# A change to a kernel

A Trainium2 kernel in raw Bass. Each change is traced through the code before it is run; then its result is given, and at the end why.

## The inputs

From the reference program:

~~~python
D_MODEL = 1024
BATCH = 1
SEQ = 1024
DEPTH = 2
DEC_BATCH = 8
DEC_SEQ = 4
PAST_LEN = 2048
PAGE_SIZE = 128
N_A_LAYERS = DEPTH // 2
N_B_LAYERS = DEPTH - N_A_LAYERS
SSM_GROUP = 16
SSM_GROUPS = D_MODEL // SSM_GROUP
SSM_STATE = 64
DT_MIN = 1e-3
DT_MAX = 1e-1
HEAD_DIM = 64
HEADS_PER_BRANCH = D_MODEL // HEAD_DIM
KV_HEADS_PER_BRANCH = 4
Q_PER_KV = HEADS_PER_BRANCH // KV_HEADS_PER_BRANCH
BRANCHES = ((128, 1), (512, 4), (2048, 16))
N_BRANCH = len(BRANCHES)
Q_WIDTH = N_BRANCH * HEADS_PER_BRANCH * HEAD_DIM
KV_WIDTH = N_BRANCH * 2 * KV_HEADS_PER_BRANCH * HEAD_DIM
ATTN_OUT = HEADS_PER_BRANCH * HEAD_DIM
D_FF = 4 * D_MODEL
ROPE_THETA = 10000.0
NORM_EPS = 1e-6
MAX_Q_BLOCK = 128
kernel_name = "yoco_s5_dilated_swa_decode_step"
~~~

The reference program's inputs, by name, type and shape:

~~~text
x_prompt: float32 [1, 1024, 1024]
x_sample: float32 [8, 4, 1024]
cache_kv_w128: float32 [8, 128, 2, 4, 64]
cache_kv_w512: float32 [8, 512, 2, 4, 64]
cache_kv_w2048: float32 [8, 2048, 2, 4, 64]
state_ssm_re: float32 [1, 8, 64, 64]
state_ssm_im: float32 [1, 8, 64, 64]
norm_mix: float32 [2, 1024]
norm_ffn: float32 [2, 1024]
ssm_a_re: float32 [1, 64, 64]
ssm_a_im: float32 [1, 64, 64]
ssm_log_dt: float32 [1, 64]
ssm_b_re: float32 [1, 64, 64, 16]
ssm_b_im: float32 [1, 64, 64, 16]
ssm_c_re: float32 [1, 64, 16, 64]
ssm_c_im: float32 [1, 64, 16, 64]
ssm_d: float32 [1, 1024]
w_glu: float32 [1, 1024, 2048]
kv_norm: float32 [1024]
w_kv: float32 [1024, 1536]
w_q: float32 [1, 1024, 3072]
w_o: float32 [1, 1024, 1024]
w_up: float32 [2, 1024, 4096]
w_down: float32 [2, 4096, 1024]
final_norm: float32 [1024]
~~~

## The kernel

This version passes the check below. Parts that the changes do not touch are left out, as marked.

~~~python
import concourse.bass as bass
from concourse import mybir
from contextlib import ExitStack
F32 = mybir.dt.float32
F32R = mybir.dt.float32r
ACT = mybir.ActivationFunctionType
ALU = mybir.AluOpType
AX = mybir.AxisListType
D = 1024
SEQ = 1024
NS, TS = 8, 4
NSMP = NS * TS
NT = SEQ + NSMP
KT = D // 128
TG, TW = 3, NT // 3
G, PST, GC = 64, 64, 16
NQ = G // 2
L = 8
NCH = SEQ // L
# ... lines 20 to 27 left out
RS_AT = H_AT + KT * NT * 4
# ... lines 29 to 33 left out
HIDL_AT = HIDH_AT + 4 * NT * 4
RAW_AT = HIDL_AT + 4 * NT * 4
WH_AT = RAW_AT + 2 * 8192
WL_AT = WH_AT + 2 * 8192
TOP_AT = WL_AT + 2 * 8192
# ... lines 39 to 61 left out
        self.ps = ctx.enter_context(nc.psum_tensor("PS", [128, 8, 512], F32))
# ... lines 63 to 80 left out
    def at(self, name, shape, dt, offset):
        return self.nc.alloc_sbuf_tensor_at(name, shape, dt, offset=self.base + offset)
    def dram(self, name, shape):
        return self.nc.dram_tensor(name, shape, F32).ap()
class Ahead:
# ... lines 86 to 89 left out
    def load(self, sp, slot=None):
        for at, dst, src in self.loads:
            if slot is None or at == slot:
                sp.dma_start(dst, src).then_inc(self.w_in[at], 16)
    def hi(self, act, slot=None):
        for s in range(2) if slot is None else (slot,):
            act.wait_ge(self.w_in[s], self.per_slot)
            self.nc.scalar.activation(self.m.wh[:, s, :], self.m.raw[:, s, :], ACT.Copy).then_inc(self.w_hi, 1)
    def lo(self, dve, slot=None):
        for s in range(2) if slot is None else (slot,):
            dve.wait_ge(self.w_hi, s + 1)
            self.nc.vector.tensor_tensor(self.m.wl[:, s, :], self.m.raw[:, s, :], f32(self.m.wh[:, s, :]),
                                         ALU.subtract).then_inc(self.w_lo, 1)
# ... lines 103 to 105 left out
class Norm:
    def __init__(self, nc, m, gain, at, frees=0, sums=0):
# ... lines 108 to 110 left out
        self.x_free, self.x_hi, self.x_lo, self.squared, self.gathered, self.parts, self.summed, self.mean, self.final = m.norm_signals
# ... lines 112 to 116 left out
    def hi(self, act, k):
        scale = 1.0 if self.gain is None else self.m.gain[:, self.gain, k:k + 1]
        self.nc.scalar.activation(self.m.xh[:, k, :], self.m.h[:, k, :], ACT.Copy, scale=scale).then_inc(self.x_hi, 1)
    def lo(self, dve, k):
        m = self.m
        dve.wait_ge(self.x_hi, self.at8 + k + 1)
        if self.gain is None:
            ins = self.nc.vector.tensor_tensor(m.xl[:, k, :], m.h[:, k, :], f32(m.xh[:, k, :]), ALU.subtract)
        else:
            ins = self.nc.vector.scalar_tensor_tensor(out=m.xl[:, k, :], in0=m.h[:, k, :], scalar=m.gain[:, self.gain, k:k + 1],
                                                      in1=f32(m.xh[:, k, :]), op0=ALU.mult, op1=ALU.subtract)
        ins.then_inc(self.x_lo, 1)
# ... lines 129 to 141 left out
    def split_sum(self, dve):
# ... lines 143 to 145 left out
        self.nc.vector.tensor_tensor(self.sqr[:, 1, :], self.sq[:, 1, :], f32(self.sqr[:, 0, :]), ALU.subtract).then_inc(self.parts, 1)
    def sum_up(self, pe, outs):
        pe.wait_ge(self.parts, self.at2 + 2)
        for out, lo in outs:
# ... lines 150 to 152 left out
        mm.then_inc(self.summed, 1)
# ... lines 154 to 176 left out
def mlp_phase(nc, m, block, phase, ahead, norm, free, w_up, w_down, tail):
# ... lines 178 to 180 left out
    sig = Signals(m, phase)
# ... lines 182 to 186 left out
    def load(sp, c, j):
        raw = m.raw[:, j % 2, :]
        if j < 2:
            src = up_v[:, :, bass.ds(c * 512 + 256 * j, 256)]
            dst = raw.rearrange("p (k n) -> p k n", k=KT)
        else:
            src = down_v[:, bass.ds(c * 4, 4), 512 * (j - 2):512 * (j - 1)]
            dst = raw.rearrange("p (k n) -> p k n", k=4)
        sp.dma_start(dst, src).then_inc(w_in[j % 2], 16)
# ... lines 196 to 208 left out
    def _(act):
        def split_hi(c, j):
            act.wait_ge(w_in[j % 2], 16 * (2 * c + j // 2) + 16)
            nc.scalar.activation(m.wh[:, j % 2, :], m.raw[:, j % 2, :], ACT.Copy).then_inc(w_hi, 1)
        def body(c):
            for j in range(4):
                if j < 2:
                    for i in (2 * j, 2 * j + 1):
# ... lines 217 to 221 left out
                        nc.scalar.activation(m.hidh[:, i, :], m.tmp[:, 1, :], ACT.Copy).then_inc(hid_hi, 1)
# ... lines 223 to 230 left out
    def _(dve):
        def split_lo(c, j):
            dve.wait_ge(w_hi, 4 * c + j + 1)
            nc.vector.tensor_tensor(m.wl[:, j % 2, :], m.raw[:, j % 2, :], f32(m.wh[:, j % 2, :]),
                                    ALU.subtract).then_inc(w_lo, 1)
        def mean(part):
            dve.wait_ge(norm.summed, norm.sums + part + 1)
# ... lines 238 to 244 left out
        def body(c):
            first = isinstance(c, int) and c == 0
            for j in range(4):
                if j < 2:
                    for i in (2 * j, 2 * j + 1):
# ... lines 250 to 255 left out
                        nc.vector.tensor_tensor(m.hidl[:, i, :], m.tmp[:, 1, :], f32(m.hidh[:, i, :]),
                                                ALU.subtract).then_inc(hid_lo, 1)
# ... lines 258 to 334 left out
    sig = Signals(m, phase)
# ... lines 336 to 338 left out
def mix_product_phase(nc, m, block, phase, w, gated, ahead, norm, w_next, before=None, ready=None):
    NB = KT if gated else KT // 2
    sig = Signals(m, phase)
# ... lines 342 to 370 left out
    def _(act):
        def split_hi(b2, s):
            act.wait_ge(w_in[s], per_load * b2 + per_load)
            nc.scalar.activation(m.wh[:, s, :], m.raw[:, s, :], ACT.Copy).then_inc(w_hi, 1)
# ... lines 375 to 400 left out
    def _(dve):
        def split_lo(n, s):
            dve.wait_ge(w_hi, n + 1)
            nc.vector.tensor_tensor(m.wl[:, s, :], m.raw[:, s, :], f32(m.wh[:, s, :]),
                                    ALU.subtract).then_inc(w_lo, 1)
# ... lines 406 to 472 left out
XR_AT = TOP_AT + 4192
GS_AT = XR_AT + 6144
PW_AT = RS_AT
CRI_AT = PW_AT + 2 * 9 * NQ * 4
LAM_AT = CRI_AT + 2 * NQ * GC * 4
SX_AT = LAM_AT + 4 * NQ * 4
WT_AT = SX_AT + 2 * NS * NQ * 4
RSQ_AT = WT_AT + 4 * L * GC * 4
UC = NCH + 2 * NS
SEG = 8
NSEG = NCH // SEG
# ... lines 484 to 487 left out
class S5Mem:
    def __init__(self, m):
        at = m.at
        self.xt = at("XT", [128, L, D], F32, U2_AT)
        self.e = at("E", [128, NQ, 2, 128], F32, EY_AT)
        self.t = at("T", [128, G, 128], F32, EY_AT)
        self.y1 = at("Y1", [128, KT, L, 128], F32, EY_AT)
        self.ur = at("UR", [128, G, L, GC], F32, W_AT)
        self.w = at("W", [128, NQ, 2, L, GC], F32, W_AT)
        self.dgm = [at("DGM0", [32, NQ // 2, GC], F32, XH_AT), at("DGM1", [32, NQ // 2, GC], F32, XL_AT)]
        self.urs = at("URS", [NS, (G + 2) * TS * GC], F32, XS_AT)
# ... lines 499 to 505 stand in the diff
        self.cst = at("CST", [128, 2, 8, PST], F32, XS_AT + 16896)
        self.braw = at("BRAW", [128, 2, NQ, GC], F32, XS_AT + 20992)
        self.arow = at("AROW", [NQ, 3, 128], F32, XS_AT + 25088)
        self.dgr = at("DGR", [NQ, 2, 32], F32, XS_AT + 26624)
        self.ldt = at("LDT", [NQ, 2], F32, XS_AT + 26880)
        self.h0r = at("H0R", [128, 2, 2, 128], F32, XS_AT + 27136)
        self.grow = at("GROW", [1, 2, NQ * GC], F32, XS_AT + 29184)
        self.grows = at("GROWS", [48, 128], F32, XS_AT + 33280)
        self.xr = [at("XR", [128, 2, 512], F32, XR_AT), at("XR2", [128, 2, 512], F32, RAW_AT + 12288)]
        self.pt = at("PT", [128, 2, SEG, NQ], F32, XR_AT + 4096)
        self.strow = at("STROW", [128, 6, 128], F32, XR_AT)
        self.gs = at("GS", [128, KT, NSMP], F32, GS_AT)
        self.pw = at("PW", [128, 2, 9, NQ], F32, PW_AT)
        self.cri = at("CRI", [128, 2, NQ, GC], F32, CRI_AT)
        self.lam = at("LAM", [128, 2, 2, NQ], F32, LAM_AT)
        self.sx = at("SX", [128, 2, NS, NQ], F32, SX_AT)
# ... lines 522 to 531 stand in the diff
        self.pa = at("PA", [128, 1024], F32, H_AT + 12288)
        self.pb = at("PB", [128, 1024], F32, H_AT + 16384)
        self.bb = at("BB", [128, 2, NQ, GC], F32, H_AT + 20480)
        self.junk = at("JUNK", [128, 2, D], F32, H_AT + 24576)
        self.one = at("ONE", [1, 64], F32, H_AT + 32768)
        self.dgmask = at("DGMASK", [32, GC], F32, H_AT + 33024)
    def xr_of(self, u):
        return self.xr[u % 4 // 2][:, u % 2]
    def states(self, lo):
        return self.xs[:, lo:lo + NCH].rearrange("p (s i) a q -> p s i a q", i=SEG)
    def u2v(self):
        return self.u2[:, 0:G * UC].rearrange("p (g j) -> p g j", j=UC)
    def u2_of(self, g, lo, n):
        return self.u2[:, UC * g + lo:UC * g + lo + n]
def bc(ap, axis, n):
    v = ap.unsqueeze(axis)
    shape = list(v.shape)
    shape[axis] = n
    return v.to_broadcast(shape)
class S5:
    def __init__(self, nc, m, s):
        sig = Signals(m, "s5")
# ... lines 554 to 559 left out
        self.sq_smp, self.local, self.carried, self.k_out = (sig(n) for n in ("sq_smp", "local", "carried", "k_out"))
        self.squared, self.rs_step, self.root, self.u_rows, self.u_smp, self.u_zero, self.b_zero = (
            sig(n) for n in ("squared", "rs_step", "root", "u_rows", "u_smp", "u_zero", "b_zero"))
        self.u_turned, self.u_kept, self.s_turned, self.us_kept, self.et_ready, self.et_turned, self.e_kept = (
            sig(n) for n in ("u_turned", "u_kept", "s_turned", "us_kept", "et_ready", "et_turned", "e_kept"))
        self.inc_done, self.inc_kept, self.w_ready, self.t_zero = (sig(n) for n in ("inc_done", "inc_kept", "w_ready", "t_zero"))
        self.xr_in = [sig(f"xr_in{b}") for b in range(4)]
# ... lines 567 to 572 stand in the diff
        pe.wait_ge(self.gelu, 2 * k + 2)
        if k:
            pe.wait_ge(self.x_lo, k)
        else:
            pe.wait_ge(self.st_kept, 1)
        for t in range(L):
            mm = self.nc.tensor.transpose(self.m.ps[:, 6 + t // 4, 128 * (t % 4):128 * (t % 4) + 128], self.s.y1[:, k, t, :], self.m.ident[:])
        mm.then_inc(self.y_turned, 1)
def s5_phase(nc, m, block, s, f, a, outs, ahead):
    ps = m.ps
    S = lambda i: s.scr[:, i, :]
# ... lines 584 to 589 stand in the diff
        return 128 if unit(u)[0] < L else NSMP
    def set_of(x):
# ... lines 592 to 597 stand in the diff
        for i, n in enumerate(("re", "im")):
            sp.dma_start(s.arow[:, i, :], a["ssm_a_" + n][0].rearrange("(q r) p -> q (r p)", r=2)).then_inc(f.row_in, 16)
        sp.dma_start(s.ldt[:], a["ssm_log_dt"][0].rearrange("(q r) -> q r", r=2)).then_inc(f.row_in, 16)
        for i, n in enumerate(("ssm_d", "norm_mix")):
            sp.dma_start(s.dgr[:, i, :], a[n][0].rearrange("(q x) -> q x", x=32)).then_inc(f.row_in, 16)
        sp.dma_start(s.sxt[:], a["x_sample"]).then_inc(f.smp_in, 16)
        for t in range(L):
            sp.dma_start(s.xt[:, t, :], xp[:, t, :]).then_inc(f.x_in[t // 2], 16)
        sp.wait_ge(f.t_zero, 1)
        sp.wait_ge(f.k_kept, 4)
# ... lines 608 to 619 stand in the diff
            sp.dma_start(outs[8 + i].rearrange("a b (q r) p -> (a b q) (r p)", r=2), s.strow[0:NQ, i, :]).then_inc(f.st_out, 16)
            ov = outs[10 + i].rearrange("a n (q r) p -> (a n q) (r p)", r=2)
            for j in range(2):
                sp.dma_start(ov[128 * j:128 * j + 128, :], s.strow[:, 2 + 2 * i + j, :]).then_inc(f.st_out, 16)
        sp.wait_ge(f.st_out, 96)
    @block.gpsimd
    def _(pool):
        pool.dma_start(s.grow[:], a["norm_mix"][0:1].rearrange("l (q r c) -> l r q c", r=2, c=GC)).then_inc(f.g_in, 16)
        for i, n in enumerate(("re", "im")):
            pool.dma_start(s.braw[:, i], a["ssm_b_" + n][0].rearrange("(q r) p c -> (r p) q c", r=2)).then_inc(f.b_in, 16)
        for i, n in enumerate(("re", "im")):
            pool.dma_start(s.cst[:, i], a["ssm_c_" + n][0].rearrange("(b g) c p -> (g c) b p", g=8)).then_inc(f.c_in, 16)
        for i, n in enumerate(("re", "im")):
            hv = a["state_ssm_" + n][0].rearrange("n (q r) p -> (n q) (r p)", r=2)
            pool.dma_start(s.h0r[:, i], hv.rearrange("(j x) y -> x j y", j=2)).then_inc(f.h_in, 16)
        for i, n in enumerate(("norm_mix", "norm_ffn")):
# ... lines 636 to 638 left out
        step = Chain(pool, f.rs_step)
        for x in range(2):
            rs = s.rsq[:, :, set_of(x)]
            if x == 0:
                pool.wait_ge(f.sq_smp, TS)
            else:
                pool.wait_ge(f.squared, L)
# ... lines 646 to 651 left out
        pool.wait_ge(f.u_smp, TS)
        nc.gpsimd.memset(s.bblk[:], 0.0).then_inc(f.b_zero, 1)
        pool.wait_ge(f.b_zero, 1)
        pool.wait_ge(f.u_rows, L)
# ... lines 656 to 658 left out
        def load_x(u):
            t, half = unit(u)
            src = xp[:, t, :] if t < L else xs_rows
            pool.dma_start(s.xr_of(u)[0:h_rows(u), :], src[:, 512 * half:512 * half + 512]).then_inc(f.xr_in[u % 4], 16)
# ... lines 663 to 666 left out
        nc.gpsimd.memset(s.t[:], 0.0).then_inc(f.t_zero, 1)
        pool.wait_ge(f.t_zero, 1)
# ... lines 669 to 677 left out
        ins.then_inc(f.s_state, 1)
        for u in range(4, UNITS):
            pool.wait_ge(f.h_turned, u - 3)
            load_x(u)
    @block.scalar
    def _(act):
        def square(t):
# ... lines 685 to 689 left out
            nc.scalar.activation(s.junk[:, t % 2], s.xt[:, t, :], ACT.Square, accum_out=s.rsq[:, 0, TS + t:TS + t + 1]).then_inc(f.squared, 1)
# ... lines 691 to 702 left out
        def scale_rows(lo, n):
            for t in range(lo, lo + n):
                nc.scalar.activation(s.ur[:, :, t, :], s.xt[:, t, :].rearrange("p (g c) -> p g c", c=GC), ACT.Copy,
                                     scale=s.rsq[:, 1, TS + t:TS + t + 1]).then_inc(f.u_rows, 1)
        def keep_e(ch):
            act.wait_ge(f.et_turned, ch + 1)
            nc.scalar.activation(s.e[:, 4 * ch:4 * ch + 4].rearrange("p q i s -> p (q i s)"), bank4(6, 2), ACT.Copy).then_inc(f.e_kept, 1)
        def keep_u(b):
            act.wait_ge(f.u_turned, b + 1)
            nc.scalar.activation(s.u2v()[:, 4 * b:4 * b + 4, 0:NCH], ps[:, b % 4, :].rearrange("p (g j) -> p g j", j=NCH),
                                 ACT.Copy).then_inc(f.u_kept, 1)
        def keep_sample():
# ... lines 715 to 719 left out
            nc.scalar.activation(s.u2v()[0:64, G - 1, NCH + NS:UC], ps[0:64, 5, 0:NS], ACT.Copy).then_inc(f.us_kept, 1)
        def keep_increments(p):
# ... lines 722 to 725 left out
            nc.scalar.activation(s.sx[:, :, :, 2 * p:2 * p + 2].rearrange("p i n q -> p n i q"), v[:, NCH:NCH + NS],
                                 ACT.Copy).then_inc(f.inc_kept, 1)
# ... lines 728 to 737 left out
        for t in range(4, L):
            square(t)
        act.wait_ge(f.c_t, 1)
        for r, half in enumerate((slice(0, 64), slice(64, 128))):
            for i in range(2):
                src = ps[half, 2 + 2 * i:4 + 2 * i, :].rearrange("p b (q r c) -> p (b q) r c", r=2, c=GC)[:, :, r, :]
                nc.scalar.activation(s.cri[half, i], src, ACT.Copy, scale=-1.0 if i else 1.0).then_inc(f.c_kept, 1)
        act.wait_ge(f.h_t, 1)
        nc.scalar.activation(s.h0[:].rearrange("p i n q -> p (i n q)"), ps[:, 1, :], ACT.Copy)
        nc.scalar.activation(m.gain[:].rearrange("p a k -> p (a k)")[:, 0:48], ps[:, 7, 0:48], ACT.Copy).then_inc(f.c_kept, 1)
# ... lines 748 to 757 left out
        act.wait_ge(f.u_rows, L)
# ... lines 759 to 763 left out
                keep_sample()
        for p in range(16):
            keep_increments(p)
        for b in range(4):
# ... lines 768 to 785 stand in the diff
                                 ACT.Gelu_apprx_tanh).then_inc(f.ys_rows, 1)
        act.wait_ge(f.ys_turned, 1)
        nc.scalar.activation(s.gs[:].rearrange("p k (n t) -> p k t n", t=TS),
                             bank4(6, 2).rearrange("p (k t x) -> p k t x", k=KT, t=TS)[:, :, :, 0:NS], ACT.Copy).then_inc(f.ys_kept, 1)
# ... lines 790 to 803 stand in the diff
                nc.scalar.activation(m.xh[:, k - 1, 0:SEQ], bank4(6, 2), ACT.Copy).then_inc(f.x_hi, 1)
    @block.vector
    def _(dve):
        step = Chain(dve, f.step_v)
        nc.vector.memset(m.eps[:], EPS)
        nc.vector.memset(s.one[:], 1.0)
        nc.vector.memset(s.rsq[:, 0, 0:TS], 1.0).then_inc(f.set0, 1)
# ... lines 811 to 813 left out
        nc.vector.memset(s.pw[:, 0, 0, :], 1.0)
        nc.vector.memset(s.pw[:, 1, 0, :], 0.0)
        nc.vector.memset(s.urs[:, 0:TS * GC], 0.0)
        nc.vector.memset(s.urs[:, (G + 1) * TS * GC:(G + 2) * TS * GC], 0.0)
        dve.wait_ge(f.row_in, 80)
        nc.vector.tensor_copy(s.arow[:, 2, :].rearrange("q (r p) -> q r p", r=2), bc(s.ldt[:], 2, PST))
        nc.vector.tensor_tensor(s.dgr[:, 0, :], s.dgr[:, 0, :], s.dgr[:, 1, :], ALU.mult).then_inc(f.dt_row, 1)
        dve.wait_ge(f.ident_in, 16)
        nc.vector.tensor_tensor(s.dgmask[:], m.ident[0:32, 0:GC], m.ident[0:32, GC:2 * GC], ALU.add).then_inc(f.set0, 1)
# ... lines 823 to 829 left out
        src = S(6)
        for part in PI_PARTS:
            step(nc.vector.scalar_tensor_tensor(out=S(7), in0=S(10), scalar=-part, in1=src, op0=ALU.mult, op1=ALU.add))
            src = S(7)
        step(nc.vector.tensor_scalar(S(7), S(7), PI_MAX, -PI_MAX, ALU.min, ALU.max))
        dve.wait_ge(f.set0, 4)
        for i in range(2):
            nc.vector.tensor_tensor(s.dgm[i][:], bc(s.dgmask[:], 1, NQ // 2), bc(ps[0:32, 0, 96 + 16 * i:112 + 16 * i], 2, GC), ALU.mult)
# ... lines 838 to 873 left out
        def powers(p, lo, n):
            pr, pi = p[:, 0, lo:lo + n, :], p[:, 1, lo:lo + n, :]
# ... lines 876 to 885 left out
        def make_e(ch):
            qs = slice(4 * ch, 4 * ch + 4)
# ... lines 888 to 903 left out
        for r in range(2):
            half = slice(64 * r, 64 * r + 64)
            nc.vector.tensor_copy(s.bblk[half, :, :, 16 * r:16 * r + 16], s.bb[half].rearrange("p i q c -> p q i c")).then_inc(f.params, 1)
        dve.wait_ge(f.c_kept, 5)
        dve.wait_ge(f.u_turned, 16)
        for ch in range(4):
            qs = slice(8 * ch, 8 * ch + 8)
            v = lambda ap: ap[:].rearrange("p (q t c) -> p q t c", q=8, t=L)
            pv = [bc(s.pw[:, i, 1:9, qs].rearrange("p t q -> p q t"), 3, GC) for i in range(2)]
            cr, nci = (bc(s.cri[:, i, qs, :], 2, L) for i in range(2))
# ... lines 914 to 926 left out
        for n in (1, 2, 4):
            powers(s.pt, 0, n)
        for i in range(2):
            nc.vector.tensor_copy(s.lam_seg[:, 0, i], s.pt[:, 0, SEG - 1, :])
        nc.vector.tensor_copy(s.lam_seg[:, 1, 0], s.pt[:, 1, SEG - 1, :])
        step(nc.vector.tensor_scalar(s.lam_seg[:, 1, 1], s.pt[:, 1, SEG - 1, :], -1.0, None, ALU.mult))
# ... lines 933 to 935 left out
        after, tt = s.states(1), s.xtmp
        for i in range(1, SEG):
            x = bc(after[:, :, i - 1].rearrange("p s a q -> p s (a q)"), 2, 2)
            lam = bc(s.lam[:].rearrange("p b a q -> p b (a q)"), 1, NSEG)
            step(nc.vector.tensor_tensor(tt[:].rearrange("p s b a q -> p s b (a q)"), lam, x, ALU.mult))
            step(nc.vector.tensor_tensor(after[:, :, i], after[:, :, i], tt[:, :, 0], ALU.add))
            ins = nc.vector.tensor_tensor(after[:, :, i], after[:, :, i], tt[:, :, 1, ::-1], ALU.add)
            if i < SEG - 1:
# ... lines 944 to 946 left out
        dve.wait_ge(f.s_state, 1)
        for j in range(SEG, NCH, SEG):
            step(nc.vector.tensor_tensor(s.ct[:], s.lam_seg[:], bc(s.xs[:, j], 1, 2), ALU.mult))
            step(nc.vector.tensor_tensor(s.xs[:, j + SEG], s.xs[:, j + SEG], s.ct[:, 0], ALU.add))
            ins = nc.vector.tensor_tensor(s.xs[:, j + SEG], s.xs[:, j + SEG], s.ct[:, 1, ::-1], ALU.add)
            if j < NCH - SEG:
                step(ins)
        ins.then_inc(f.carried, 1)
        def keep_states():
            dve.wait_ge(f.st_t, 1)
            dve.wait_ge(f.h_kept, UNITS)
            nc.vector.tensor_copy(s.strow[0:NQ, 0:2, :].rearrange("p i n -> p (i n)"), ps[0:NQ, 6, 0:256])
            nc.vector.tensor_copy(s.strow[:, 2:6, :].rearrange("p i n -> p (i n)"), ps[:, 7, :]).then_inc(f.st_kept, 1)
        def low(k):
# ... lines 961 to 992 stand in the diff
        tr = nc.tensor.transpose
        pe.wait_ge(f.ident_in, 16)
        pe.wait_ge(f.dt_row, 1)
        for i in range(3):
# ... lines 997 to 1026 left out
        def turn_u(b):
            if b == 0:
                pe.wait_ge(f.u_rows, L)
# ... lines 1030 to 1034 left out
        def turn_sample():
            pe.wait_ge(f.u_smp, TS)
# ... lines 1037 to 1065 left out
        for b in range(4):
            pe.wait_ge(f.w_ready, b + 1)
            if b >= 2:
                pe.wait_ge(f.k_kept, b - 1)
            for mq in range(2 * b, 2 * b + 2):
                col = 128 * (mq % 2)
                out = [ps[32 * x:32 * x + 32, 4 + b % 2, col:col + 128] for x in range(4)]
                for i in range(2):
                    for x in range(4):
                        q = 4 * mq + x
                        nc.tensor.matmul(out[x][:, 0:GC], s.bblk[:, q, i, :], s.cri[:, i, q, :], start=(i == 0), stop=False)
                for x in range(4):
                    q = 4 * mq + x
                    nc.tensor.matmul(out[x][:, 0:GC], m.ident[0:32, 0:32], s.dgm[q // 16][:, q % 16, :], start=False, stop=True)
                for i in range(2):
                    for x in range(4):
                        q = 4 * mq + x
                        mm = nc.tensor.matmul(out[x][:, GC:128], s.bblk[:, q, i, :], s.w[:, q, i, 0:L - 1, :].rearrange("p t c -> p (t c)"),
                                              start=(i == 0), stop=(i == 1))
            mm.then_inc(f.k_done, 1)
        def sample_out(k, x, r, n):
            return ps[32 * x:32 * x + n, 6 + r, 64 * k:64 * k + 64]
        def turn_x(u):
            n = h_rows(u)
            pe.wait_ge(f.xr_in[u % 4], 16 * (u // 4 + 1))
            if u >= 4:
                pe.wait_ge(f.h_kept, u - 3)
            else:
                pe.wait_ge(f.inc_kept, NQ // 2)
            for k in range(4):
# ... lines 1096 to 1110 stand in the diff
                    g = 8 * k + 2 * x + r
                    nc.tensor.matmul(sample_out(k, x, r, 32), s.u2_of(g, NCH + NS, 32), s.t[:, g, 0:64], start=(k == 0), stop=False)
        for k in range(KT):
            for i in range(2):
                for r in range(2):
                    for x in range(4):
                        half, q = slice(64 * r, 64 * r + 64), 4 * k + x
                        mm = nc.tensor.matmul(sample_out(k, x, r, NS), s.h0[half, i, :, q], s.w[half, q, i, 0:TS, :].rearrange("p t c -> p (t c)"),
# ... lines 1119 to 1125 stand in the diff
        for k in range(KT):
            for t in range(TS):
                for x in range(4):
                    rows = slice(32 * x, 32 * x + 32)
                    c = 128 * (k % 4) + 32 * t
                    mm = nc.tensor.matmul(ps[rows, 6 + k // 4, c:c + 32], s.ysr[rows, k, t, :], m.ident[rows, rows],
                                          start=True, stop=True)
        mm.then_inc(f.ys_turned, 1)
        pe.wait_ge(f.carried, 1)
        pe.wait_ge(f.s_state, 1)
        pe.wait_ge(f.ys_kept, 1)
        for i in range(2):
            tr(ps[0:NQ, 6, 128 * i:128 * i + 128], s.xs[:, NCH, i, :], m.ident[:])
            for j in range(2):
                mm = tr(ps[:, 7, 128 * (2 * i + j):128 * (2 * i + j) + 128],
                        s.sx[:, i, 4 * j:4 * j + 4, :].rearrange("p n q -> p (n q)"), m.ident[:])
# ... lines 1142 to 1158 stand in the diff
N_GR, N_STEPS = 12, 96
CHUNKS = ((0, 384), (384, 384), (768, NT - 768))
KIND = ("kv", "kv", "kv", "q0", "q0", "q0", "vt", "q1", "q1", "q1", "kt", "st")
class AttnMem:
    def __init__(self, m):
        at = m.at
# ... lines 1165 to 1178 left out
        self.raw = at("ARAW", [128, 2, KT, 128], F32, RAW_AT)
        self.wh = at("AWH", [128, 2, KT, 128], F32R, RAW_AT + 8192)
        self.wl = at("AWL", [128, 2, KT, 128], F32R, RAW_AT + 16384)
        self.rope = at("ROPE", [128, 2, NT], F32, RAW_AT + 24576)
        self.qa = at("QA", [128, 2, NT], F32, RAW_AT + 33024)
        self.qb0 = at("QB0", [128, NT], F32, RAW_AT + 41472)
        self.rsv = at("RSV", [128, NT], F32, RAW_AT + 45696)
        self.qs = at("QS", [128, 3, 8, NSMP], F32, TOP_AT + 768)
# ... lines 1187 to 1190 left out
        self.cc = at("CC", [128, 10, NTT, 4], F32, TOP_AT + 9728)
# ... lines 1192 to 1214 left out
        self.cr = at("CR", [64, 512], F32R, SMALL_AT + 1536)
# ... lines 1216 to 1255 left out
class ColTiles:
# ... lines 1257 to 1277 left out
    def hi(self, act, c):
        act.wait_ge(self.w_g, c + 1)
        self.nc.scalar.activation(self.s.wh[:, c % 2], self.s.raw[:, c % 2], ACT.Copy).then_inc(self.w_hi, 1)
    def lo(self, dve, c):
        dve.wait_ge(self.w_hi, c + 1)
        self.nc.vector.tensor_tensor(self.s.wl[:, c % 2], self.s.raw[:, c % 2], f32(self.s.wh[:, c % 2]),
                                     ALU.subtract).then_inc(self.w_lo, 1)
# ... lines 1285 to 1315 left out
class Mixing:
# ... lines 1317 to 1319 left out
        sig = Signals(m, "mi")
# ... lines 1321 to 1323 left out
        self.ex, self.exd, self.step, self.made, self.turned, self.kept = (sig(n) for n in ("ex", "exd", "step", "made", "turned", "kept"))
# ... lines 1325 to 1334 left out
    def load_maxima(self, eng, g, sem):
# ... lines 1336 to 1339 left out
        for r in range(8):
            src = s.mld[g].rearrange("(r i) b t c -> r b t i c", r=8)[r, 0]
            eng.dma_start(s.ml3[:, 0, r].rearrange("p x h -> p (x h)"), src).then_inc(sem, 16)
            src = s.mld[g].rearrange("(e i) b (q h) c -> e b q h i c", e=2, h=2)[r // 4, 1, r % 4]
            eng.dma_start(s.ml3[:, 1, r].rearrange("p x h -> p (x h)"), src).then_inc(sem, 16)
# ... lines 1345 to 1366 left out
    def part(self, g, b, x):
        return self.s.ml[:, g, 2, :, x, :] if b == 2 else self.s.ml3[:, b, :, x, :]
    def dve_maxima(self, dve, g):
        nc, cc = self.nc, self.s.cc
# ... lines 1371 to 1374 left out
        step = Chain(dve, self.step, 6 * g)
# ... lines 1376 to 1380 left out
    def act_exp(self, act, g):
        act.wait_ge(self.ex, g + 1)
        self.nc.scalar.activation(self.s.cc[:, 4:7], self.s.cc[:, 1:4], ACT.Exp).then_inc(self.exd, 1)
    def dve_weights(self, dve, g):
        nc, cc = self.nc, self.s.cc
        dve.wait_ge(self.exd, g + 1)
        step = Chain(dve, self.step, 6 * g + 2)
# ... lines 1388 to 1401 left out
    def act_keep(self, act, g, src):
        if g:
            act.wait_ge(self.ct_out, 16 * g)
        self.nc.scalar.activation(self.s.ct[:], src, ACT.Copy).then_inc(self.kept, 1)
# ... lines 1406 to 1427 left out
    def act_rows(self, act, g):
# ... lines 1429 to 1431 left out
        self.nc.scalar.activation(self.s.cr[:], self.s.cr_raw[:], ACT.Copy).then_inc(self.row_hi, 1)
# ... lines 1433 to 1442 left out
    def dve_rows(self, dve, g):
# ... lines 1444 to 1447 left out
        self.nc.vector.scalar_tensor_tensor(out=s.cr[:], in0=f32(s.cr[:]), scalar=s.low_rows[:, 0:1], in1=s.cr_raw[:], op0=ALU.mult, op1=ALU.add).then_inc(self.rows, 1)
# ... lines 1449 to 1514 left out
        elif x in (14, 15, 19):
            self.dve_weigh(dve, w, (14, 15, 19).index(x))
        elif x in (16, 20):
            self.dve_add(dve, w, (x - 12) // 4)
        elif x in (23, 24, 28):
            self.dve_weigh(dve, w + 1, (23, 24, 28).index(x))
        elif x in (25, 29):
            self.dve_add(dve, w + 1, (x - 21) // 4)
class SampleKeys:
    def __init__(self, nc, m, s):
        sig = Signals(m, "sk")
# ... lines 1526 to 1542 left out
        ps = self.m.ps
# ... lines 1544 to 1558 left out
    def keep_act(self, act, c):
        act.wait_ge(self.turned, c + 1)
        dst, src = self.place(c)
        self.nc.scalar.activation(dst, src, ACT.Copy).then_inc(self.kept[0], 1)
    def keep_dve(self, dve, c):
        dve.wait_ge(self.turned, c + 1)
        dst, src = self.place(c)
        self.nc.vector.tensor_copy(dst, src).then_inc(self.kept[1], 1)
# ... lines 1567 to 1577 left out
def attention_phase(nc, m, block, s, a, outs, w, norm, mlp, mix, keys_s):
    ps = m.ps
# ... lines 1580 to 1590 left out
    sig = Signals(m, "at")
# ... lines 1592 to 1629 left out
    def _(pool):
        def kv_out(n, kind):
# ... lines 1632 to 1635 left out
            if kind == "vt":
                pool.wait_ge(kept, N_IT * n + 7)
                for t in kept_tiles(b):
                    for dst, part in tile_rows(outs[2 + b][0][:, 1].rearrange("t h e -> t (h e)")[:, e], b, t, first):
                        pool.dma_start(dst, s.v[part, n % 3, t, :]).then_inc(v_st, 16)
            elif kind == "kt":
                pool.wait_ge(kept, N_IT * n + 11)
                for i, t in enumerate(kept_tiles(b)):
                    for dst, part in tile_rows(outs[2 + b][0][:, 0].rearrange("t h e -> t (h e)")[:, e], b, t, first):
                        pool.dma_start(dst, s.kout[part, i, :]).then_inc(k_st, 16)
# ... lines 1646 to 1677 left out
    def _(act):
        def keep(i):
# ... lines 1680 to 1682 left out
            if kind == "vt":
# ... lines 1684 to 1686 left out
                nc.scalar.activation(s.v[:, n % 3].rearrange("p t e -> p (t e)"), ps[:, i % 3, :], ACT.Copy).then_inc(kept, 1)
            elif kind == "kt":
# ... lines 1689 to 1691 left out
                nc.scalar.activation(s.kout[:].rearrange("p t e -> p (t e)")[:, 0:w_], ps[:, i % 3, 0:w_], ACT.Copy).then_inc(kept, 1)
            elif kind == "st":
# ... lines 1694 to 1698 left out
                nc.scalar.activation(s.sout[:], ps[0:32, i % 3, 0:64], ACT.Copy).then_inc(kept, 1)
            else:
# ... lines 1701 to 1705 left out
                nc.scalar.activation(s.qa[:, c % 2, lo:lo + k], ps[:, i % 3, 0:k], ACT.Copy).then_inc(kept, 1)
# ... lines 1707 to 1720 left out
        def keep_p(u):
# ... lines 1722 to 1726 left out
            nc.scalar.activation(s.pts[:, u % 2, 0:2, 0:k], ps[:, 5, :].rearrange("p (r n) -> p r n", r=2)[:, :, 0:k],
                                 ACT.Copy).then_inc(p_kept0, 1)
        def keep_o(u):
# ... lines 1730 to 1732 left out
            nc.scalar.activation(s.ot[:, u % RO].rearrange("p j q -> p (j q)"), ps[:, 7, 0:256], ACT.Copy).then_inc(o_kept, 1)
# ... lines 1734 to 1759 left out
    def _(dve):
# ... lines 1761 to 1771 left out
        def rotate(c):
# ... lines 1773 to 1796 left out
            if kind:
                nc.vector.tensor_tensor(by_tile(s.qt[:, n % 2, kind - 1], b, 1), xa, xb, ALU.add)
                nc.vector.tensor_tensor(s.qs[:, b, 2 * g + kind - 1], qa[:, SEQ:NT], qb[:, SEQ:NT], ALU.add).then_inc(roped, 1)
# ... lines 1800 to 1840 left out
        dve.wait_ge(norm.summed, norm.sums + 1)
# ... lines 1842 to 1862 left out
    def _(pe):
# ... lines 1864 to 1897 left out
        def score(u):
# ... lines 1899 to 1905 left out
            for r in range(4):
                half = slice(64 * (r % 2), 64 * (r % 2) + 64)
# ... lines 1908 to 1957 left out
def sample_phase(nc, m, block, s, a, mix, wo, keys_s):
    ps = m.ps
    sig = Signals(m, "sm")
# ... lines 1961 to 2037 left out
    def _(act):
        for sem, n in s.o_stored:
            act.wait_ge(sem, n)
        for u in range(8):
# ... lines 2042 to 2058 left out
            nc.scalar.activation(s.spt[0:96, u % 2, 3, :], ps[0:96, 5, 384:512], ACT.Copy).then_inc(kept_p, 1)
# ... lines 2060 to 2068 left out
        for k in range(KT):
# ... lines 2070 to 2073 left out
            nc.scalar.activation(m.xl[:, k, 0:SEQ], result(k), ACT.Copy).then_inc(x_hi, 1)
            if k == 5:
                act.wait_ge(placed, 8)
                nc.scalar.activation(m.xl[:, :, SEQ:NT], s.at_s[:], ACT.Copy).then_inc(s_hi, 1)
        wo.hi(act, 1)
    @block.vector
    def _(dve):
# ... lines 2081 to 2093 left out
        def place(u):
            g, t = u // 4, u % 4
            dve.wait_ge(picked, u + 1)
            src = ps[0:64, 6, 256:384].rearrange("p (n k r) -> p k n r", n=4, r=2)
# ... lines 2098 to 2101 left out
        def low(k):
            dve.wait_ge(x_hi, k + 1)
            nc.vector.tensor_tensor(m.xh[:, k, 0:SEQ], result(k), f32(m.xl[:, k, 0:SEQ]), ALU.subtract).then_inc(x_lo, 1)
# ... lines 2105 to 2144 left out
        nc.vector.tensor_tensor(m.xh[:, :, SEQ:NT], s.at_s[:], f32(m.xl[:, :, SEQ:NT]), ALU.subtract).then_inc(s_lo, 1)
# ... lines 2146 to 2234 left out
def final_phase(nc, m, block, outs, tail):
    ps, norm, yf = m.ps, tail.norm, tail.yf
    sig = Signals(m, "fin")
# ... lines 2238 to 2269 left out
    def _(act):
# ... lines 2271 to 2275 left out
        for t in range(9):
            n = rows(t)
            act.wait_ge(turned, t + 1)
            nc.scalar.activation(yr[0:n, t, 0:512], ps[0:n, 2 * (t % 3), :], ACT.Copy, scale=fs[0:n, 5, t:t + 1]).then_inc(kept0, 1)
    @block.vector
    def _(dve):
        step = Chain(dve, f_step)
# ... lines 2283 to 2311 left out
        s5, at = S5Mem(m), AttnMem(m)
# ... lines 2313 to 2374 left out
~~~

## The check

Each version is built for the chip and then run in the instruction-level simulator with its race detector on. The run must end, and the outputs must be finite and agree with the reference within bounds. A version can fail by a data race, a semaphore race, a deadlock, NaN or inf, wrong values, a read of memory that it has not written, or a refusal by the build. The simulator fills memory that was never written with NaN and refuses most reads of bytes that still belong to an earlier tile.

## Change 1, to the kernel above

~~~diff
--- before.py
+++ after.py
@@ -499,7 +499,7 @@
         self.xs = at("XS", [128, NCH + 1, 2, NQ], F32, XS_AT)
         self.bblk = at("BBLK", [128, NQ, 2, 32], F32, RAW_AT)
         self.ksb = at("KSB", [128, KT, 128], F32, RAW_AT + 8192)
-        self.ysr = at("YSR", [128, KT, TS, 32], F32, RAW_AT + 8192)
+        self.ysr = at("YSR", [128, KT, TS, 32], F32, XR_AT)
         self.stmp = at("STMP", [128, 2, NS, NQ], F32, WT_AT)
         self.u2 = at("U2", [128, G * UC + 24], F32, U2_AT)
         self.sxt = at("SXT", [NS, TS, D], F32, RAW_AT)
@@ -522,10 +522,8 @@
         self.rsq = at("RSQ", [128, 4, TS + L], F32, RSQ_AT)
         self.lam_seg = at("LAM_SEG", [128, 2, 2, NQ], F32, SMALL_AT + 1312)
         self.xtmp = at("XTMP", [128, NSEG, 2, 2, NQ], F32, H_AT + 4096)
-        self.crot = at("CROT", [128, 2, NSEG - 1, 2, NQ // 2], F32, CRI_AT)
         self.ct = at("CT", [128, 2, 2, NQ], F32, WT_AT)
-        self.c0 = at("C0", [128, NSEG - 1, 2, NQ // 2], F32, WT_AT)
-        self.c1 = at("C1", [128, NSEG - 1, 2, NQ // 2], F32, PW_AT)
+        self.cc = [at(f"C{i}", [128, NSEG - 1, SEG // 2, NQ // 2], F32, RAW_AT + 8192 + 4096 * i) for i in range(2)]
         self.h0 = at("H0", [128, 2, NS, NQ], F32, SMALL_AT + 1824)
         self.scr = at("SCR", [128, 32, NQ], F32, H_AT)
         self.et = at("ET", [128, 2, 4, 2, L, GC], F32, H_AT + 4096)
@@ -567,6 +565,7 @@
         self.h_turned, self.h_kept, self.k_done, self.k_kept = (sig(n) for n in ("h_turned", "h_kept", "k_done", "k_kept"))
         self.ys_done, self.ys_rows, self.ys_turned, self.ys_kept, self.s_state = (
             sig(n) for n in ("ys_done", "ys_rows", "ys_turned", "ys_kept", "s_state"))
+        self.own_done, self.own_kept, self.summed = sig("own_done"), sig("own_kept"), sig("summed")
         self.scanned, self.st_t, self.st_kept, self.st_out, self.y_done, self.gelu, self.y_turned, self.x_hi, self.x_lo = (
             sig(n) for n in ("scanned", "st_t", "st_kept", "st_out", "y_done", "gelu", "y_turned", "x_hi", "x_lo"))
     def turn_y(self, pe, k):
@@ -584,6 +583,7 @@
     xp = a["x_prompt"][0].rearrange("(p t) d -> p t d", p=128)
     xs_rows = a["x_sample"].rearrange("n t d -> (n t) d")
     UNITS = 2 * (L + 1)
+    OWN_KEPT = range(3, KT - 1)
     def unit(u):
         return u % (L + 1), 1 - u // (L + 1)
     def h_rows(u):
@@ -592,6 +592,8 @@
         return slice(TS, TS + L) if x else slice(0, TS)
     def bank4(lo, n):
         return ps[:, lo:lo + n, :].rearrange("p b n -> p (b n)")
+    def y_view(k, r):
+        return s.y1[:, k].rearrange("p t (x r c) -> p r x t c", r=2, c=GC)[:, r]
     @block.sync
     def _(sp):
         sp.dma_start(m.ident[:], a["c_ident"]).then_inc(f.ident_in, 16)
@@ -608,12 +610,10 @@
         tv = s.t[:].rearrange("p (m x r) n -> p m x r n", x=4, r=2)
         for t in range(L):
             for x in range(4):
-                for r in range(2):
-                    sp.dma_start(tv[GC * t:GC * t + GC, :, x, r, GC * t:128],
-                                 s.ksb[32 * x + 16 * r:32 * x + 16 * r + 16, :, 0:128 - GC * t]).then_inc(f.k_out, 16)
+                sp.dma_start(tv[GC * t:GC * t + GC, :, x, 0, GC * t:128],
+                             s.ksb[32 * x:32 * x + 16, :, 0:128 - GC * t]).then_inc(f.k_out, 16)
         ahead.load(sp, 0)
-        sp.wait_ge(f.ys_turned, 1)
-        sp.wait_ge(f.s_state, 1)
+        sp.wait_ge(f.scanned, 2)
         ahead.load(sp, 1)
         sp.wait_ge(f.st_kept, 1)
         for i in range(2):
@@ -768,18 +768,29 @@
             act.wait_ge(f.k_done, b + 1)
             nc.scalar.activation(s.ksb[:, 2 * b:2 * b + 2].rearrange("p m n -> p (m n)"),
                                  ps[:, 4 + b % 2, 0:256], ACT.Copy).then_inc(f.k_kept, 1)
+        act.wait_ge(f.t_zero, 1)
+        act.wait_ge(f.k_kept, 4)
+        tv = s.t[:].rearrange("p (m x r) n -> p m x r n", x=4, r=2)
+        for t in range(L):
+            for x in range(4):
+                act.dma_start(tv[GC * t:GC * t + GC, :, x, 1, GC * t:128],
+                              s.ksb[32 * x + 16:32 * x + 32, :, 0:128 - GC * t]).then_inc(f.k_out, 16)
         act.wait_ge(f.params, 2)
         act.wait_ge(f.w_ready, 4)
         for u in range(UNITS):
             t, half = unit(u)
             if u == UNITS // 2:
+                for k in OWN_KEPT:
+                    act.wait_ge(f.own_done, k - OWN_KEPT[0] + 1)
+                    for r in range(2):
+                        nc.scalar.activation(y_view(k, r), ps[:, 2 * (k % 3) + r, :].rearrange("p (x t c) -> p x t c", x=4, c=GC),
+                                             ACT.Copy).then_inc(f.own_kept, 1)
                 act.wait_ge(f.local, 1)
             act.wait_ge(f.h_turned, u + 1)
             n = h_rows(u)
             nc.scalar.activation(m.h[:, 4 * half:4 * half + 4, 128 * t:128 * t + n],
                                  ps[:, u % 4, :].rearrange("p (k c) -> p k c", k=4)[:, :, 0:n], ACT.Copy).then_inc(f.h_kept, 1)
         act.wait_ge(f.ys_done, 1)
-        act.wait_ge(f.k_out, 1024)
         for r in range(2):
             nc.scalar.activation(s.ysr[:, :, :, GC * r:GC * r + GC],
                                  ps[:, 6 + r, :].rearrange("p (k t c) -> p k t c", k=KT, c=GC),
@@ -790,14 +801,17 @@
         ahead.hi(act, 0)
         act.wait_ge(f.ys_kept, 1)
         for k in range(KT + 1):
-            if k == 3:
+            if k == 6:
                 ahead.hi(act, 1)
             if k < KT:
-                act.wait_ge(f.y_done, k + 1)
                 for r in range(2):
-                    nc.scalar.activation(s.y1[:, k].rearrange("p t (x r c) -> p r x t c", r=2, c=GC)[:, r],
-                                         ps[:, 2 * (k % 3) + r, :].rearrange("p (x t c) -> p x t c", x=4, c=GC),
-                                         ACT.Gelu_apprx_tanh).then_inc(f.gelu, 1)
+                    if k in OWN_KEPT:
+                        act.wait_ge(f.summed, 2 * (k - OWN_KEPT[0]) + r + 1)
+                        src = y_view(k, r)
+                    else:
+                        act.wait_ge(f.y_done, k + 1)
+                        src = ps[:, 2 * (k % 3) + r, :].rearrange("p (x t c) -> p x t c", x=4, c=GC)
+                    nc.scalar.activation(y_view(k, r), src, ACT.Gelu_apprx_tanh).then_inc(f.gelu, 1)
             if k:
                 act.wait_ge(f.y_turned, k)
                 nc.scalar.activation(m.xh[:, k - 1, SEQ:NT], s.gs[:, k - 1], ACT.Copy)
@@ -961,32 +975,40 @@
             dve.wait_ge(f.x_hi, k + 1)
             nc.vector.tensor_tensor(m.xl[:, k, SEQ:NT], s.gs[:, k], f32(m.xh[:, k, SEQ:NT]), ALU.subtract)
             nc.vector.tensor_tensor(m.xl[:, k, 0:SEQ], bank4(6, 2), f32(m.xh[:, k, 0:SEQ]), ALU.subtract).then_inc(f.x_lo, 1)
-            if k == 3 or k == 5:
-                ahead.lo(dve, k // 5)
+            if k == 3 or k == 6:
+                ahead.lo(dve, k // 6)
+        def sum_own(k):
+            dve.wait_ge(f.y_done, k + 1)
+            for r in range(2):
+                v = ps[:, 2 * (k % 3) + r, :].rearrange("p (x t c) -> p x t c", x=4, c=GC)
+                nc.vector.tensor_tensor(y_view(k, r), v, y_view(k, r), ALU.add).then_inc(f.summed, 1)
         dve.wait_ge(f.carried, 1)
-        dve.wait_ge(f.k_done, 4)
+        dve.wait_ge(f.k_out, 1024)
+        dve.wait_ge(f.h_turned, UNITS)
         for half in range(2):
             qs = slice(NQ // 2 * half, NQ // 2 * half + NQ // 2)
-            c, cr = s.states(0)[:, 1:NSEG, 0, :, qs], s.crot[:, half]
-            nc.vector.tensor_scalar(cr[:, :, 0], c[:, :, 1], -1.0, None, ALU.mult)
-            step(nc.vector.tensor_copy(cr[:, :, 1], c[:, :, 0]))
-            for i in range(SEG - 1):
-                x = after[:, 1:NSEG, i, :, qs]
-                pr, pi = (bc(bc(s.pt[:, j, i, qs], 1, 2), 1, NSEG - 1) for j in range(2))
-                nc.vector.tensor_tensor(s.c0[:], c, pr, ALU.mult)
-                step(nc.vector.tensor_tensor(s.c1[:], cr, pi, ALU.mult))
-                step(nc.vector.tensor_tensor(x, x, s.c0[:], ALU.add))
-                ins = nc.vector.tensor_tensor(x, x, s.c1[:], ALU.add)
-                if i < SEG - 2:
-                    step(ins)
-                else:
-                    ins.then_inc(f.scanned, 1)
-                    dve.wait_ge(f.scanned, half + 1)
-                if half and i == 1:
-                    keep_states()
-                if half and i == 4:
-                    low(0)
+            for part, (lo, n) in enumerate(((0, SEG // 2), (SEG // 2, SEG // 2 - 1))):
+                c0, c1 = (s.cc[j][:, :, 0:n] for j in range(2))
+                carry = [bc(s.states(0)[:, 1:NSEG, 0, j, qs], 2, n) for j in range(2)]
+                pw = [bc(s.pt[:, j, lo:lo + n, qs], 1, NSEG - 1) for j in range(2)]
+                for j, op in enumerate((ALU.subtract, ALU.add)):
+                    x = after[:, 1:NSEG, lo:lo + n, j, qs]
+                    nc.vector.tensor_tensor(c0, carry[0], pw[j], ALU.mult)
+                    step(nc.vector.tensor_tensor(c1, carry[1], pw[1 - j], ALU.mult))
+                    step(nc.vector.tensor_tensor(x, x, c0, ALU.add))
+                    ins = nc.vector.tensor_tensor(x, x, c1, op)
+                    if part and j:
+                        ins.then_inc(f.scanned, 1)
+                        dve.wait_ge(f.scanned, half + 1)
+                    else:
+                        step(ins)
+                    if half and not part and not j:
+                        keep_states()
+                    if half and part and not j:
+                        low(0)
         for k in range(1, KT):
+            if k + 1 in OWN_KEPT:
+                sum_own(k + 1)
             low(k)
     @block.tensor
     def _(pe):
@@ -1096,15 +1118,26 @@
                 mm = tr(ps[:, u % 4, 128 * k:128 * k + n], s.xr_of(u)[0:n, 128 * k:128 * k + 128], m.ident[0:n, 0:n])
             mm.then_inc(f.h_turned, 1)
         def take_u(k):
-            if k >= 3:
-                pe.wait_ge(f.gelu, 2 * k - 4)
+            if k in OWN_KEPT:
+                if k - 3 in OWN_KEPT:
+                    pe.wait_ge(f.own_kept, 2 * (k - 3 - OWN_KEPT[0]) + 2)
+            elif k > 3:
+                pe.wait_ge(f.summed, 2 * (k - 3 - OWN_KEPT[0]) + 2)
             for j in range(8):
                 g = 8 * k + j
-                nc.tensor.matmul(ps[:, 2 * (k % 3) + j % 2, 128 * (j // 2):128 * (j // 2) + 128], s.u2_of(g, 0, NCH), s.t[:, g, :],
-                                 start=(j < 2), stop=False)
-        for u in range(UNITS):
+                mm = nc.tensor.matmul(ps[:, 2 * (k % 3) + j % 2, 128 * (j // 2):128 * (j // 2) + 128], s.u2_of(g, 0, NCH), s.t[:, g, :],
+                                      start=(j < 2), stop=(k in OWN_KEPT and j >= 6))
+            return mm
+        for u in range(UNITS // 2):
             turn_x(u)
         pe.wait_ge(f.k_out, 1024)
+        pe.wait_ge(f.h_kept, UNITS // 2)
+        pe.wait_ge(f.k_kept, 4)
+        for k in OWN_KEPT:
+            take_u(k).then_inc(f.own_done, 1)
+        pe.wait_ge(f.own_kept, 2 * len(OWN_KEPT))
+        for u in range(UNITS // 2, UNITS):
+            turn_x(u)
         for k in range(KT):
             for r in range(2):
                 for x in range(4):
@@ -1119,7 +1152,6 @@
                                          start=False, stop=(k == KT - 1 and i == 1))
         mm.then_inc(f.ys_done, 1)
         pe.wait_ge(f.h_kept, UNITS)
-        pe.wait_ge(f.k_kept, 4)
         for k in range(3):
             take_u(k)
         pe.wait_ge(f.ys_rows, 2)
@@ -1142,17 +1174,23 @@
         mm.then_inc(f.st_t, 1)
         for k in range(KT):
             pe.wait_ge(f.scanned, k // 4 + 1)
+            if k in OWN_KEPT:
+                if k - 3 in OWN_KEPT:
+                    pe.wait_ge(f.summed, 2 * (k - 3 - OWN_KEPT[0]) + 2)
+                else:
+                    pe.wait_ge(f.gelu, 2 * k - 4)
             for x in range(4):
                 for i in range(2):
                     for r in range(2):
                         half, q = slice(64 * r, 64 * r + 64), 4 * k + x
                         mm = nc.tensor.matmul(ps[:, 2 * (k % 3) + r, 128 * x:128 * x + 128], s.xs[half, 0:NCH, i, q],
-                                              s.w[half, q, i].rearrange("p t c -> p (t c)"), start=False, stop=(x == 3 and i == 1))
+                                              s.w[half, q, i].rearrange("p t c -> p (t c)"),
+                                              start=(k in OWN_KEPT and x == 0 and i == 0), stop=(x == 3 and i == 1))
             mm.then_inc(f.y_done, 1)
             if k:
                 f.turn_y(pe, k - 1)
-                if k + 2 < KT:
-                    take_u(k + 2)
+                if k + 1 < KT and k + 1 not in OWN_KEPT and k + 1 > 2:
+                    take_u(k + 1)
         f.turn_y(pe, KT - 1)
 RO = 4
 N_IT, LEAD = 12, 6
~~~

### Trace

1. Hunks in order.
- `ysr` moves from RAW_AT+8192 to XR_AT.
- `crot`, `c0` and `c1` go. `cc` C0/C1 are placed at RAW_AT+8192 and RAW_AT+12288.
- New signals `own_done`, `own_kept`, `summed`, plus `OWN_KEPT = range(3, KT - 1)` and `y_view` into `s.y1`.
- sp issues only the r=0 half of the ksb→t DMAs; `ahead.load(sp, 1)` now waits on `scanned` 2.
- ACT issues the r=1 half. At u == 9 it copies PSUM into `y_view(k, r)`. The `k_out` wait before `ysr` goes. `ahead.hi(act, 1)` moves to k == 6, and the gelu source is y1 for k in OWN_KEPT.
- DVE: `lo` moves to k 3 and 6, `sum_own` is new, the scan is rewritten, and the waits become `k_out` 1024 and `h_turned` UNITS.
- PE: `take_u` gets new waits and stop flags. `turn_x` is split 9 + 9 with take_u(3..6) between, and the y loop gets new waits and start flags.

2. Sizes. `ysr` is 8*4*32*4 = 4096 B, the same as `xr[0]`, and ends where `pt` starts (XR_AT+4096). The earlier readers of `xr[0]` are transposes that precede the `ys_done` matmul on PE, and matmuls complete in program order, as the Trainium skill's TensorE page states. ACT waits `ys_done` before writing `ysr`. `strow` reuses those bytes only after `st_t`, which PE raises after reading `ysr`. The move is ordered.

3. C0 and C1. NSEG = 16, so each is 15*4*16*4 = 3840 B. C0 lies on `ksb`, and the DMAs reading it finish at `k_out` 1024: sp 8*4 = 32 and ACT 8*4 = 32 make 64 DMAs, times 16 = 1024. C1 lies on XR2, whose readers finish at `h_turned` 18. Both waits stand before the scan. `ahead.load(sp, 1)` overwrites both after `scanned` 2, which the last reader of C1 raises; C0's last read was stepped before it.

4. The ACT-issued DMAs wait `t_zero` 1 and `k_kept` 4, so `t` is cleared and `ksb` is complete. They write r=1 and sp writes r=0, so the destinations are disjoint. All consumers of `t` wait for the full 1024.

5. Early products, PSUM side. PE has turned units 0..8, then waits `k_out` 1024, `h_kept` 9 and `k_kept` 4. take_u(3) uses banks 0,1; take_u(4) 2,3; take_u(5) 4,5; take_u(6) 0,1 again after `own_kept` 2. Banks 0..3 were drained by `h_kept` 9, and banks 4,5 by `k_kept`. Start at j<2 clears one bank each, and later j write fresh columns. ACT waits `own_done` 1..4, then PE waits `own_kept` 8 before turn_x(9) touches bank 1. No collision and no cycle: ACT reaches these copies right after its ninth `h_kept`.

6. Early products, SBUF side. What bytes does ACT overwrite? `self.t = at("T", [128, G, 128], F32, EY_AT)` and `self.y1 = at("Y1", [128, KT, L, 128], F32, EY_AT)` share a base, and each is 32768 B per partition. y1[:, k] is bytes 4096k..4096k+4095. t[:, g] is 512g..512g+511, so y1[:, k] is exactly t groups 8k..8k+7. For k = 3, take_u(3) has read groups 24..31 before `own_done` 1, so that overwrite harms no take_u. The same holds for 4, 5 and 6. After `own_kept` 8, t groups 24..55 hold prompt partial sums.

7. Who else reads `t` afterwards? After turn_x(9..17), PE runs the sample product: `g = 8 * k + 2 * x + r` and `nc.tensor.matmul(sample_out(k, x, r, 32), s.u2_of(g, NCH + NS, 32), s.t[:, g, 0:64], start=(k == 0), stop=False)` for k in 0..7. First trip, k=0: g 0..7, intact. Middle trip, k=3, x=0, r=0: g=24, where t[:, 24, 0:64] is now the first bytes of y1[:, 3]. Last trip, k=7: g=56, intact. So k = 3..6 multiply sample inputs by prompt results.

8. Could something restore `t` between? The printed writers are the gpsimd memset and the 64 DMAs, all finished before `k_out` 1024. Nothing printed between `own_kept` 8 and the sample matmuls writes EY_AT. In the earlier order y1 was first written by the gelus, after `ys_done`; that protection is gone for blocks 3..6. The read is ordered by `pe.wait_ge(f.own_kept, 8)`, so it is no race, and the bytes are written and finite.

9. Where it goes: banks 6,7 → Gelu into `ysr` → `ys_turned` → `gs` → `m.xh[:, k, SEQ:NT]` and `m.xl`, hence the sample rows of everything downstream. Half of the feature blocks are wrong by the size of the data itself.

10. Main y loop. k=3,4,5 wait `gelu` 2,4,6 and k=6 waits `summed` 2. Start at x==0, i==0 opens each bank of an own block. take_u(7) is issued at k=6 after `summed` 4, for banks 2,3 last used by k=4. DVE at k=2 runs sum_own(3) on `y_done` 4; PE before that needs only x_lo 1 and gelu 4 (turn_y(1)), both available. At k=5 sum_own(6) waits `y_done` 7; PE needs x_lo 4, given by low(3). No cycle.

11. `ahead.hi(act, 1)` at k=6 precedes `x_hi` 7, and `ahead.lo(dve, 1)` follows low(6), which waited for that. take_u(7) now reads `u2` one block later, after turn_y(5); U2_AT's placement is not printed, so nothing is claimed there.

12. Scan. Carry j=0 times power j minus or plus carry j=1 times power 1-j gives the complex real and imaginary parts. Writes touch xs 8s+1..8s+7 and carries read xs 8s, so they are disjoint. Each dependent pair has a `step`, and the last goes through `scanned`.

13. Weighing. Steps 6 to 8 give a fault certain on every schedule: sample products for groups 24..55 read `t` after y1 has replaced it. It is ordered and finite, so neither a race nor NaN is expected. The bytes were written, though through the other name, which leaves a smaller chance of a refusal as a foreign read; both tensors are fixed overlays that stay allocated. The forecast is finite sample outputs that disagree with the reference.

Verdict before the run: it gives wrong values (chance of passing: 4 in 100).

### Result

The version read memory that it had not written, or went out of bounds.

~~~text
RuntimeError: Attempt to read data for sbuf tensor T_65 (id: 22) accessed memory that's potentially conflicting with
  - Y1_66 (line 82, 
~~~

## Trying a fix

Step 7 found it. T_65 is `s.t`, Y1_66 is `s.y1`; both start at `EY_AT`. The sample product reads groups 24 to 55 after the copies gated by `own_done` put `y1` there. The repair finishes those reads before the first `own_done`. The message is cut after "line 82".

~~~diff
--- before.py
+++ after.py
@@ -1134,9 +1134,4 @@
         pe.wait_ge(f.h_kept, UNITS // 2)
         pe.wait_ge(f.k_kept, 4)
-        for k in OWN_KEPT:
-            take_u(k).then_inc(f.own_done, 1)
-        pe.wait_ge(f.own_kept, 2 * len(OWN_KEPT))
-        for u in range(UNITS // 2, UNITS):
-            turn_x(u)
         for k in range(KT):
             for r in range(2):
@@ -1152,4 +1147,9 @@
                                          start=False, stop=(k == KT - 1 and i == 1))
         mm.then_inc(f.ys_done, 1)
+        for k in OWN_KEPT:
+            take_u(k).then_inc(f.own_done, 1)
+        pe.wait_ge(f.own_kept, 2 * len(OWN_KEPT))
+        for u in range(UNITS // 2, UNITS):
+            turn_x(u)
         pe.wait_ge(f.h_kept, UNITS)
         for k in range(3):
~~~

All sample reads of `t` now precede `own_done` 1 on PE. Their banks 6 and 7 are untouched by the own products and by `turn_x`. `ys_done` no longer covers the late transposes from `xr[0]`, but ACT waits for `h_turned` 18 before it writes `ysr`. The remaining risks are a left-out earlier user of banks 6 and 7, the later `take_u(7)` read of `u2`, and a fault hidden in the rewritten scan. A pass is likely. Chance of passing: 83 in 100.

The patched version passed the check.

The run confirms that finishing the sample reads of `t` before `own_done` 1 clears the refusal and exposes no second fault; the patched version was not run on a chip. The patch cures the fault and keeps the early products. It gives up their place ahead of the sample product. Only the loop that reads `s.t` had to move: the `s.h0` and `s.w` loop, with `ys_done`, could have stayed after `turn_x`.

## Why change 1 failed

The rule comes from the check: most reads under one name of bytes last written under another are refused. Waits cannot help when the read comes second, because they only put it firmly after the overwrite.

Before the change the first writes to `y1` were the gelus, and ACT reached them only after `ys_done`, which the last sample matmul raises. The early copies into `y_view(k, r)` no longer stand behind that signal.

By the code, a chip would be harmed too: four of eight feature blocks of the sample product would multiply by prompt partial sums, finite but wrong (not run).

The trace in hindsight. Steps 6 to 8 found the real cause, with the right groups and the right order. The error is in step 13: "The bytes were written, though through the other name, which leaves a smaller chance of a refusal as a foreign read; both tensors are fixed overlays that stay allocated." That treated ownership as a matter of allocation. The stated check refuses "most reads of bytes that still belong to an earlier tile", and nothing exempts fixed overlays. The step should have ranked the refused read above wrong values, because the read is met before any output is compared.

The wrong sample rows that step 9 foresees are what a machine without this check would give.

To carry over. When a change writes one overlay earlier, list every later read through the other name and compare byte ranges. If such a read is ordered after the write, and the bytes have not been written again under the name that reads them, this check in most cases stops at the read itself, ahead of any comparison of outputs.
